# A change to a kernel

A Trainium2 kernel in Tile. Each change is traced through the code before it is run; then its result is given, and at the end why.

## The inputs

From the reference program:

~~~python
D_MODEL = 1024
BATCH = 1
SEQ = 2048
DEPTH = 1
DEC_BATCH = 8
DEC_SEQ = 1
PAST_LEN = 2048
PAGE_SIZE = 128
N_HEADS = 8
N_KV_HEADS = 2
HEAD_DIM = 64
GROUP = N_HEADS // N_KV_HEADS
ATTN_W = N_HEADS * HEAD_DIM
KV_W = N_KV_HEADS * HEAD_DIM
CONV_CH = D_MODEL - ATTN_W
MIX_W = ATTN_W + CONV_CH
IN_W = ATTN_W + 2 * KV_W + 2 * CONV_CH
CONV_WIDTH = 31
WINDOW = 128
BLOCK = 128
N_BUCKETS = 32
MAX_DISTANCE = WINDOW
N_META = 16
D_FF = 4 * D_MODEL
EPS = 1e-6
kernel_name = "hymba_swa_sink_conformer_conv_decoder_step"
_drawn_inputs = setup_inputs
def setup_inputs(seed: int = 0) -> dict:
    key = jax.random.key(seed)
    ks = jax.random.split(key, 20)
    f = jnp.float32
    nrm = lambda k, shape, sc: jax.random.normal(k, shape, f) * sc
    return {
        'x_prompt': nrm(ks[0], (BATCH, SEQ, D_MODEL), 1.0),
        'x_sample': nrm(ks[1], (DEC_BATCH, DEC_SEQ, D_MODEL), 1.0),
        'cache_k': nrm(ks[2], (DEPTH, DEC_BATCH, WINDOW, N_KV_HEADS, HEAD_DIM), 1.0),
        'cache_v': nrm(ks[3], (DEPTH, DEC_BATCH, WINDOW, N_KV_HEADS, HEAD_DIM), 1.0),
        'state_conv': nrm(ks[4], (DEPTH, DEC_BATCH, CONV_WIDTH - 1, CONV_CH), 0.5),
        'meta_tokens': nrm(ks[5], (N_META, D_MODEL), 1.0),
        'rel_bias': nrm(ks[6], (N_BUCKETS, N_HEADS), 0.5),
        'norm1_g': 1.0 + nrm(ks[7], (DEPTH, D_MODEL), 0.02),
        'w_in': nrm(ks[8], (DEPTH, D_MODEL, IN_W), D_MODEL ** -0.5),
        'attn_sinks': nrm(ks[9], (DEPTH, N_HEADS), 0.5),
        'conv_w': nrm(ks[10], (DEPTH, CONV_WIDTH, CONV_CH), CONV_WIDTH ** -0.5),
        'conv_b': nrm(ks[11], (DEPTH, CONV_CH), 0.02),
        'conv_ln_g': 1.0 + nrm(ks[12], (DEPTH, CONV_CH), 0.02),
        'conv_ln_b': nrm(ks[13], (DEPTH, CONV_CH), 0.02),
        'w_out': nrm(ks[14], (DEPTH, MIX_W, D_MODEL), MIX_W ** -0.5),
        'norm2_g': 1.0 + nrm(ks[15], (DEPTH, D_MODEL), 0.02),
        'w_up': nrm(ks[16], (DEPTH, D_MODEL, D_FF), D_MODEL ** -0.5),
        'w_down': nrm(ks[17], (DEPTH, D_FF, D_MODEL), D_FF ** -0.5),
        'norm_f_g': 1.0 + nrm(ks[18], (D_MODEL,), 0.02),
    }
def setup_inputs(seed=0):
    import zlib
    import numpy as np
    out = dict(_drawn_inputs(seed))
    spreads = {}
    factors = {'norm1_g': 2.726,
     'attn_sinks': 23.185,
     'conv_b': 3.195,
     'conv_ln_g': 15.09,
     'conv_ln_b': 39.698,
     'norm2_g': 9.615,
     'norm_f_g': 25.254}
    for name, (base, spread) in spreads.items():
        noise = np.random.default_rng([zlib.crc32(name.encode()), seed]).standard_normal(out[name].shape)
        drawn = base * np.exp(spread * noise) if base else spread * noise
        out[name] = __import__('jax').numpy.asarray(drawn.astype(out[name].dtype))
    for name, factor in factors.items():
        out[name] = (out[name] * factor).astype(out[name].dtype)
    return out
~~~

## The kernel

This version passes the check below.

~~~python
from contextlib import ExitStack
import concourse.bass as bass
import concourse.tile as tile
from concourse import mybir
from concourse.masks import make_identity
F32 = mybir.dt.float32
F32R = mybir.dt.float32r
AF = mybir.ActivationFunctionType
ALU = mybir.AluOpType
PSUM = bass.MemoryType.PSUM
D = 1024
SEQ = 2048
NMETA = 16
NSMP = 8
HD = 64
NH = 8
WIN = 128
CW = 31
EPS = 1e-6
NEG = -1.0e30
PT = [384, 448, 448, 448, 320]
BQ = [128, 112, 112, 112, 80]
NT = len(PT)
RT = [PT[i] + (NSMP if i == NT - 1 else 0) for i in range(NT)]
TI = [RT[i] + (NMETA if i == 0 else 0) for i in range(NT)]
OFF = [TI[i] - RT[i] for i in range(NT)]
XO = [8 * sum(TI[:i]) for i in range(NT)]
YO = [8 * sum(RT[:i]) for i in range(NT)]
TM = max(TI)
TS = max(TM, CW - 1 + TI[0])
EW = 384
S_IN, S_OUT, S_FF = 0, 14, 22
NSLAB_W = 86
G1, G2, GF, CWT, CB, LG, LB, SK, SKR = 0, 8, 16, 24, 148, 152, 156, 160, 168
NSMALL = 169
HR = [slice(0, HD), slice(HD, 2 * HD)]
STEP = "step"
class Background:
    def __init__(self, clock):
        self.clock = clock
        self.gens = []
    def add(self, gen, first=False):
        if first:
            self.gens.insert(0, gen)
        else:
            self.gens.append(gen)
        return gen
    def step(self, budget):
        t0 = self.clock[0]
        for g in list(self.gens):
            while True:
                if self.clock[0] - t0 >= budget:
                    return
                try:
                    r = next(g)
                except StopIteration:
                    self.gens.remove(g)
                    break
                if r is STEP:
                    break
    def drain(self, gens=None):
        while any(g in self.gens for g in gens) if gens is not None else self.gens:
            self.step(DRAIN)
def trunk(tc, x_in, w_all, smalls, rel, ck, cv, sconv, y_out, kv_out, ck_out, cv_out, up_out, us_out):
    nc = tc.nc
    with ExitStack() as ctx:
        cp = ctx.enter_context(tc.tile_pool(name="cp", bufs=1))
        tp = ctx.enter_context(tc.tile_pool(name="tp", bufs=NSLOT))
        tm = ctx.enter_context(tc.tile_pool(name="tm", bufs=NTMP))
        sl = ctx.enter_context(tc.tile_pool(name="sl", bufs=3))
        at = ctx.enter_context(tc.tile_pool(name="at", bufs=1))
        dr = ctx.enter_context(tc.tile_pool(name="dr", bufs=1, space=bass.MemoryType.DRAM))
        pm = ctx.enter_context(tc.tile_pool(name="pm", bufs=3, space=PSUM))
        pa = ctx.enter_context(tc.tile_pool(name="pa", bufs=2, space=PSUM))
        p1 = ctx.enter_context(tc.tile_pool(name="p1", bufs=1, space=PSUM))
        clock = [0.0]
        def dcost(ap, extra=0.0):
            n = 1
            for s in ap.shape[1:]:
                n *= s
            clock[0] += n / 960.0 + 0.07 + extra
        def tt(out, a, b, op):
            dcost(out)
            return nc.vector.tensor_tensor(out, a, b, op=op)
        def stt(out, a, s, b, op0, op1):
            dcost(out, 0.06)
            return nc.vector.scalar_tensor_tensor(out, a, s, b, op0=op0, op1=op1)
        def ts(out, a, s1, s2, op0, op1=None):
            dcost(out)
            if op1 is None:
                return nc.vector.tensor_scalar(out, a, s1, None, op0=op0)
            return nc.vector.tensor_scalar(out, a, s1, s2, op0=op0, op1=op1)
        def recip(out, a):
            dcost(out)
            clock[0] += out.shape[-1] * 0.0054
            return nc.vector.reciprocal(out, a)
        def act(out, a, f, bias=0.0, scale=1.0, accum_out=None):
            if accum_out is None:
                return nc.scalar.activation(out, a, f, bias=bias, scale=scale)
            return nc.scalar.activation(out, a, f, bias=bias, scale=scale, accum_out=accum_out)
        def cpy(out, a):
            return nc.scalar.copy(out, a)
        def f(ap):
            return ap.bitcast(F32)
        def slot(dt=F32):
            t = tp.tile([128, TS], dt, tag="t", name="t")
            return t
        def tmp(dt=F32):
            t = tm.tile([128, TM], dt, tag="m", name="m")
            return t
        def misc():
            t = p1.tile([128, 512], F32, tag="st", name="st")
            return t
        def mm(out, lhsT, rhs, start, stop):
            return nc.tensor.matmul(out, lhsT, rhs, start=start, stop=stop)
        sm = cp.tile([128, NSMALL], F32, name="sm")
        nc.sync.dma_start(sm, smalls)
        relt = tp.tile([128, TM], F32, tag="t", name="relt")
        nc.sync.dma_start(relt[:33, :8 + EW], rel)
        idn = cp.tile([128, 128], F32, name="idn")
        make_identity(nc, idn)
        one = tmp()
        nc.vector.memset(one[:, :128], 1.0)
        ones = cp.tile([128, 128], F32R, name="ones")
        nc.vector.tensor_copy(ones, one[:, :128])
        epst = cp.tile([128, 1], F32, name="epst")
        nc.vector.memset(epst, EPS)
        sq0 = cp.tile([128, 1], F32, name="sq0")
        act(sq0, epst, AF.Sqrt)
        bias = cp.tile([128, NH, 256], F32, name="bias")
        scr = dr.tile([128, NH, EW], F32, name="scr")
        slabs = []
        nslab_total = NT * NSLAB_W
        order = []
        native = set()
        pos = {"dma": 0, "split": 0}
        raws = {}
        split = {}
        def dma_slab():
            k = pos["dma"]
            if k >= len(order):
                return
            if k in native:
                tag = ("raw", "whi", "wlo")[k % 3]
                r = sl.tile([128, 8, 128], F32, tag=tag, name="wnat", bufs=NRAW if tag == "raw" else NSPL)
            else:
                r = sl.tile([128, 8, 128], F32, tag="raw", name="raw", bufs=NRAW)
            nc.sync.dma_start(r, w_all[order[k]].rearrange("p (k m) -> p k m", k=8))
            raws[k] = r
            pos["dma"] += 1
        def split_slab():
            k = pos["split"]
            if k >= len(order):
                return
            while pos["dma"] <= k:
                dma_slab()
            if k in native:
                split[k] = (raws.pop(k), None)
                pos["split"] += 1
                return
            r = raws.pop(k)
            hi = sl.tile([128, 8, 128], F32R, tag="whi", name="whi", bufs=NSPL)
            lo = sl.tile([128, 8, 128], F32R, tag="wlo", name="wlo", bufs=NSPL)
            cpy(hi, r)
            tt(lo, r, f(hi), ALU.subtract)
            split[k] = (hi, lo)
            pos["split"] += 1
        pend = []
        def flush():
            while pend:
                pend.pop(0)()
        bg = Background(clock)
        cur = [0]
        def pe_step(hi, lo, n, evac, budget, late=False, parts=1):
            k = cur[0]
            cur[0] += 1
            while pos["split"] <= min(k + LA, len(order) - 1):
                split_slab()
            while pos["dma"] < min(k + LA + 1 + NRAW, len(order)):
                dma_slab()
            flush_now = late
            if flush_now:
                flush()
            wh, wl = split.pop(k)
            ps = pm.tile([128, 512], F32, tag="mm", name="mm")
            o = ps[:, :n]
            seq = []
            if lo is None:
                seq = [(wh, hi, c) for c in range(8)]
            elif late:
                for c in range(8):
                    seq += [(wh, hi, c), (wh, lo, c), (wl, hi, c)]
            else:
                for c in range(8):
                    seq += [(wh, hi, c), (wh, lo, c)]
                seq += [(wl, hi, c) for c in range(8)]
            cut = [len(seq) * (p + 1) // parts for p in range(parts)]
            for j, (w, a, c) in enumerate(seq):
                mm(o, w[:, c, :], a[c], j == 0, j == len(seq) - 1)
                if j + 1 == cut[0]:
                    old = list(pend)
                    pend.clear()
                    for e in old:
                        e()
                if j + 1 in cut:
                    bg.step(budget / parts)
            pend.append(lambda: evac(ps))
        def colsum(a, n):
            hi = tmp(F32R)
            lo = tmp(F32R)
            cpy(hi[:, :n], a[:, :n])
            tt(lo[:, :n], a[:, :n], f(hi[:, :n]), ALU.subtract)
            ps = misc()
            mm(ps[:, :n], ones, hi[:, :n], True, False)
            mm(ps[:, :n], ones, lo[:, :n], False, True)
            return ps
        def norm_stats(chunks, n, ready=None):
            ssum = None
            prev = None
            for c in range(8):
                while ready is not None and not ready(c):
                    yield STEP
                sq = tmp()
                act(sq[:, :n], chunks[c][:, :n], AF.Square)
                yield
                if c == 0:
                    prev = sq
                elif c == 1:
                    ssum = tm.tile([128, TM], F32, tag="ss", name="ss", bufs=2)
                    tt(ssum[:, :n], prev[:, :n], sq[:, :n], ALU.add)
                else:
                    tt(ssum[:, :n], ssum[:, :n], sq[:, :n], ALU.add)
                yield
            ps = colsum(ssum, n)
            yield STEP
            rt = tmp()
            act(rt[:, :n], ps[:, :n], AF.Sqrt, bias=epst, scale=1.0 / D)
            rs = tm.tile([128, TM], F32, tag="rs", name="rs", bufs=2)
            recip(rs[:, :n], rt[:, :n])
            yield rs
        def run_stats(gen, box):
            for r in gen:
                if r is None or r is STEP:
                    yield r
                else:
                    box.append(r)
        def norm_split(chunks, n, gcol, hi, lo, ready=None):
            box = []
            yield from run_stats(norm_stats(chunks, n, ready), box)
            rs = box[0]
            prev = None
            if lo is None:
                for c in range(8):
                    h = slot()
                    stt(h[:, :n], chunks[c][:, :n], sm[:, gcol + c:gcol + c + 1], rs[:, :n], ALU.mult, ALU.mult)
                    hi.append(h)
                    yield
                return
            def fin(p):
                c, h = p
                tt(lo[c][:, :n], h[:, :n], f(hi[c][:, :n]), ALU.subtract)
            for c in range(8):
                h = tmp()
                stt(h[:, :n], chunks[c][:, :n], sm[:, gcol + c:gcol + c + 1], rs[:, :n], ALU.mult, ALU.mult)
                hi.append(slot(F32R))
                lo.append(slot(F32R))
                cpy(hi[c][:, :n], h[:, :n])
                yield
                if prev is not None:
                    fin(prev)
                    yield
                prev = (c, h)
            fin(prev)
        st = [dict() for _ in range(NT)]
        def load_x(i):
            ch = []
            for c in range(8):
                t = slot()
                (nc.sync if i == 0 else nc.gpsimd).dma_start(t[:, :TI[i]], x_in[:, XO[i] + c * TI[i]:XO[i] + (c + 1) * TI[i]])
                ch.append(t)
            return ch
        def norm1_gen(i):
            x = load_x(i)
            yield STEP
            st[i]["h1h"], st[i]["h1l"] = [], (None if i < NAT else [])
            yield from norm_split(x, TI[i], G1, st[i]["h1h"], st[i]["h1l"])
        hist = {}
        def win_alloc(i):
            n = TI[i]
            s = st[i]
            if i == 0:
                k0 = slot(F32R)
                k1 = slot(F32R)
                kl = slot(F32R)
                vt = slot()
                s["kh"], s["kl"], s["vt"], s["ko"] = [k0[:, :n], k1[:, :n]], kl[:, :n], vt[:, :n], 0
                s["u"] = []
                for c in range(4):
                    t = slot()
                    nc.vector.memset(t[:, :CW - 1], 0.0)
                    s["u"].append(t[:, :CW - 1 + n])
            else:
                kk = at.tile([128, 3, 128 + TM], F32R, tag="kk", name="kk")
                vt = at.tile([128, 128 + TM], F32, tag="vt", name="vt")
                s["kh"], s["kl"], s["vt"], s["ko"] = [kk[:, 0], kk[:, 1]], kk[:, 2], vt[:, :], 128
                s["kk"] = kk
                u = at.tile([128, 4, CW - 1 + TM], F32, tag="u", name="u")
                s["u"] = [u[:, c, :] for c in range(4)]
            s["q"] = {}
        def win_evac(i, m):
            n = TI[i]
            s = st[i]
            last = i == NT - 1
            if m < 8:
                c = m // 2
                if m % 2 == 0:
                    def ev(ps):
                        sg = tmp()
                        act(sg[:, :n], ps[:, :n], AF.Sigmoid)
                        s["sg"] = sg
                else:
                    def ev(ps):
                        u = s["u"][c]
                        if i > 0:
                            cpy(u[:, :CW - 1], st[i - 1]["uh"][:, c, :])
                        tt(u[:, CW - 1:CW - 1 + n], ps[:, :n], s["sg"][:, :n], ALU.mult)
                        if c == 0:
                            uh = at.tile([128, 4, CW - 1], F32, tag="uh", name="uh", bufs=2)
                            s["uh"] = uh
                        e = CW - 1 + OFF[i] + PT[i]
                        cpy(s["uh"][:, c, :], u[:, e - (CW - 1):e])
                        s.setdefault("udone", []).append(c)
                        if c == 3 and last:
                            nc.gpsimd.dma_start(up_out, s["uh"])
            elif m == 8:
                def ev(ps):
                    o = s["ko"]
                    if i > 0:
                        p = st[i - 1]["khist"]
                        cpy(s["kk"][:, :, :128], f(p))
                    for kv in range(2):
                        hr, xr = HR[kv], HR[1 - kv]
                        kh = s["kh"][kv][:, o:o + n]
                        cpy(kh[hr], ps[hr, :n])
                        cpy(kh[xr], ps[hr, :n])
                        tt(s["kl"][hr, o:o + n], ps[hr, :n], f(kh[hr]), ALU.subtract)
                    e = o + OFF[i] + PT[i]
                    if last:
                        e0 = OFF[i] + PT[i]
                        kvo = at.tile([128, 2, 128 + NSMP], F32, tag="kvo", name="kvo")
                        s["kvo"] = kvo
                        cpy(kvo[:, 0, :], ps[:, e0 - 128:e0 + NSMP])
                    else:
                        kn = at.tile([128, 3, 128], F32R, tag="khist", name="khist")
                        if i > 0:
                            cpy(kn, f(s["kk"][:, :, e - 128:e]))
                        else:
                            cpy(kn[:, 0, :], f(s["kh"][0][:, e - 128:e]))
                            cpy(kn[:, 1, :], f(s["kh"][1][:, e - 128:e]))
                            cpy(kn[:, 2, :], f(s["kl"][:, e - 128:e]))
                        s["khist"] = kn
            elif m == 9:
                def ev(ps):
                    o = s["ko"]
                    if i > 0:
                        cpy(s["vt"][:, :128], st[i - 1]["vhist"])
                    cpy(s["vt"][:, o:o + n], ps[:, :n])
                    e = o + OFF[i] + PT[i]
                    if last:
                        cpy(s["kvo"][:, 1, :], s["vt"][:, e - 128:e + NSMP])
                        nc.gpsimd.dma_start(kv_out, s["kvo"])
                    else:
                        vn = at.tile([128, 128], F32, tag="vhist", name="vhist")
                        cpy(vn, s["vt"][:, e - 128:e])
                        s["vhist"] = vn
            else:
                def ev(ps):
                    c = m - 10
                    for kv in range(2):
                        hr, xr = HR[kv], HR[1 - kv]
                        q = slot(F32R)
                        s["q"][kv * 4 + c] = q
                        act(q[hr, :n], ps[hr, :n], AF.Copy, scale=HD ** -0.5)
                        stt(q[xr, :n], ps[hr, :n], HD ** -0.5, f(q[hr, :n]), ALU.mult, ALU.subtract)
                    if last:
                        if c == 0:
                            qs = at.tile([128, NSMP, NH], F32, tag="qs", name="qs")
                            nc.vector.memset(qs, 0.0)
                            s["qs"] = qs
                        e = OFF[i] + PT[i]
                        for kv in range(2):
                            r = HR[kv]
                            act(s["qs"][r, :, kv * 4 + c], ps[r, e:e + NSMP], AF.Copy, scale=HD ** -0.5)
            return ev
        def win_step(i, m, budget):
            n = TI[i]
            s = st[i]
            if m == 0:
                win_alloc(i)
            pe_step([t[:, :n] for t in s["h1h"]], None if i < NAT else [t[:, :n] for t in s["h1l"]], n, win_evac(i, m), budget,
                    parts=PARTS1 if i == 1 else 1)
        def cat_alloc(i):
            ch = at.tile([128, 4, TM], F32R, tag="cah", name="cah")
            cl = at.tile([128, 4, TM], F32R, tag="cal", name="cal")
            st[i]["cah"], st[i]["cal"] = ch, cl
        def attn_gen(i, blocks):
            s = st[i]
            bq = BQ[i]
            for b in blocks:
                q0 = b * bq
                qc = OFF[i] + q0
                kc = s["ko"] + qc
                k0 = max(kc - 128, 0)
                na = kc - k0
                nk = na + bq
                vps = misc()
                nc.tensor.transpose(vps[:na, 0:128], s["vt"][:, k0:kc], idn)
                nc.tensor.transpose(vps[:bq, 128:256], s["vt"][:, kc:kc + bq], idn)
                yield STEP
                vh = at.tile([128, 2, 128], F32R, tag="vh", name="vh", bufs=2)
                vl = at.tile([128, 2, 128], F32R, tag="vl", name="vl", bufs=2)
                for j, r in ((0, na), (1, bq)):
                    cpy(vh[:r, j, :], vps[:r, j * 128:(j + 1) * 128])
                    tt(vl[:r, j, :], vps[:r, j * 128:(j + 1) * 128], f(vh[:r, j, :]), ALU.subtract)
                for kv in range(2):
                    hr = HR[kv]
                    sp = []
                    for c in range(4):
                        if c % 2 == 0:
                            t = pa.tile([128, 2, 256], F32, tag="s", name="s")
                            sp.append(t)
                        o = sp[-1][:bq, c % 2, :nk]
                        q = s["q"][kv * 4 + c]
                        mm(o, q[:, qc:qc + bq], s["kh"][kv][:, k0:k0 + nk], True, False)
                        mm(o, q[hr, qc:qc + bq], s["kl"][hr, k0:k0 + nk], False, True)
                    yield STEP
                    p = at.tile([128, 4, 256], F32, tag="p", name="p", bufs=NPB)
                    mx = at.tile([128, 4], F32, tag="mx", name="mx", bufs=2)
                    nm = at.tile([128, 4], F32, tag="nm", name="nm", bufs=2)
                    es = at.tile([128, 4], F32, tag="es", name="es", bufs=2)
                    dn = at.tile([128, 4], F32, tag="dn", name="dn", bufs=2)
                    rd = at.tile([128, 4], F32, tag="rd", name="rd", bufs=2)
                    b0 = 128 - na
                    for c in range(4):
                        h = kv * 4 + c
                        dcost(p[:, c, :nk], 0.06)
                        nc.vector.tensor_tensor_reduce(
                            out=p[:bq, c, :nk], in0=sp[c // 2][:bq, c % 2, :nk], in1=bias[:bq, h, b0:b0 + nk],
                            scale=1.0, scalar=sm[:bq, SK + h:SK + h + 1], op0=ALU.add, op1=ALU.max,
                            accum_out=mx[:bq, c:c + 1])
                    ts(nm[:bq], mx[:bq], -1.0, None, ALU.mult)
                    tt(es[:bq], sm[:bq, SK + kv * 4:SK + kv * 4 + 4], mx[:bq], ALU.subtract)
                    act(es[:bq], es[:bq], AF.Exp)
                    for c in range(4):
                        act(p[:bq, c, :nk], p[:bq, c, :nk], AF.Exp, bias=nm[:bq, c:c + 1], accum_out=dn[:bq, c:c + 1])
                    yield STEP
                    tt(dn[:bq], dn[:bq], es[:bq], ALU.add)
                    recip(rd[:bq], dn[:bq])
                    for c in range(4):
                        act(p[:bq, c, :nk], p[:bq, c, :nk], AF.Copy, scale=rd[:bq, c:c + 1])
                    yield STEP
                    pp = []
                    for j, (a, r) in enumerate(((0, na), (na, bq))):
                        t = pa.tile([128, 512], F32, tag="pt", name="pt")
                        for c in range(4):
                            nc.tensor.transpose(t[:r, c * bq:(c + 1) * bq], p[:bq, c, a:a + r], idn[:bq, :bq])
                        pp.append(t)
                    yield STEP
                    pts = []
                    for j, r in ((0, na), (1, bq)):
                        ph = at.tile([128, 512], F32R, tag=f"ph{j}", name=f"ph{j}")
                        pl = at.tile([128, 512], F32R, tag=f"pl{j}", name=f"pl{j}")
                        cpy(ph[:r, :4 * bq], pp[j][:r, :4 * bq])
                        pts.append((ph, pl, r))
                    for j, r in ((0, na), (1, bq)):
                        tt(pts[j][1][:r, :4 * bq], pp[j][:r, :4 * bq], f(pts[j][0][:r, :4 * bq]), ALU.subtract)
                    yield STEP
                    ot = misc()
                    o = ot[:, :4 * bq]
                    for j, (ph, pl, r) in enumerate(pts):
                        mm(o, vh[:r, j, :], ph[:r, :4 * bq], j == 0, False)
                        mm(o, vh[:r, j, :], pl[:r, :4 * bq], False, False)
                        mm(o, vl[:r, j, :], ph[:r, :4 * bq], False, j == 1)
                    yield STEP
                    ov = ot[hr, :4 * bq].rearrange("p (c q) -> p c q", c=4)
                    ch = s["cah"][hr, :, q0:q0 + bq]
                    cpy(ch, ov)
                    tt(s["cal"][hr, :, q0:q0 + bq], ov, f(ch), ALU.subtract)
                    yield
                s["adone"] = s.get("adone", 0) + 1
        def sample_gen(i):
            s = st[i]
            e = OFF[i] + PT[i]
            qs = s["qs"]
            kvo = s["kvo"]
            nq = NSMP * NH
            sbias = at.tile([nq, 129], F32, tag="sbias", name="sbias")
            a = scr[:]
            nc.gpsimd.dma_start(sbias, bass.AP(tensor=a.tensor, offset=a.offset + 127, ap=[[EW, nq], [1, 129]]))
            scs = misc()
            def cache(src, b):
                t = at.tile([128, 128], F32, tag="ckb", name="ckb", bufs=2)
                nc.gpsimd.dma_start(t, src[:, b * 128:(b + 1) * 128])
                return t
            kbs = [cache(ck, 0), cache(ck, 1)]
            for b in range(NSMP):
                yield STEP
                kb = kbs.pop(0)
                if 0 < b < NSMP - 1:
                    kbs.append(cache(ck, b + 1))
                mm(scs[:, b * NH:(b + 1) * NH], kb, qs[:, b, :], True, True)
                yield
            yield STEP
            sct = at.tile([128, nq], F32, tag="sct", name="sct")
            cpy(sct, scs[:, :nq])
            yield STEP
            ps = misc()
            nc.tensor.transpose(ps[:nq, :128], sct, idn)
            yield STEP
            srow = at.tile([nq, 129], F32, tag="srow", name="srow")
            cpy(srow[:, :128], ps[:nq, :128])
            yield STEP
            ps = misc()
            mm(ps[:nq, :NSMP], qs.rearrange("p b h -> p (b h)"), kvo[:, 0, 128:128 + NSMP], True, True)
            yield STEP
            dm = at.tile([nq, NSMP], F32, tag="dm", name="dm")
            nc.gpsimd.memset(dm, 1.0)
            nc.gpsimd.affine_select(out=dm, in_=dm, pattern=[[-NH, NSMP]], compare_op=ALU.is_ge, fill=0.0,
                                    base=0, channel_multiplier=1)
            nc.gpsimd.affine_select(out=dm, in_=dm, pattern=[[NH, NSMP]], compare_op=ALU.is_ge, fill=0.0,
                                    base=NH - 1, channel_multiplier=-1)
            yield STEP
            sself = at.tile([nq, NSMP], F32, tag="sself", name="sself")
            tt(sself, ps[:nq, :NSMP], dm, ALU.mult)
            nc.vector.tensor_reduce(srow[:, 128:129], sself, op=ALU.add, axis=mybir.AxisListType.X)
            mx = at.tile([nq, 4], F32, tag="smx", name="smx")
            tt(srow, srow, sbias, ALU.add)
            nc.vector.tensor_reduce(mx[:, 0:1], srow, op=ALU.max, axis=mybir.AxisListType.X)
            tt(mx[:, 0:1], mx[:, 0:1], sm[:nq, SKR:SKR + 1], ALU.max)
            ts(mx[:, 1:2], mx[:, 0:1], -1.0, None, ALU.mult)
            yield
            act(mx[:, 2:3], sm[:nq, SKR:SKR + 1], AF.Exp, bias=mx[:, 1:2])
            act(srow, srow, AF.Exp, bias=mx[:, 1:2], accum_out=mx[:, 3:4])
            yield STEP
            tt(mx[:, 3:4], mx[:, 3:4], mx[:, 2:3], ALU.add)
            recip(mx[:, 3:4], mx[:, 3:4])
            ts(srow, srow, mx[:, 3:4], None, ALU.mult)
            ts(sself, dm, srow[:, 128:129], None, ALU.mult)
            yield STEP
            ps = misc()
            nc.tensor.transpose(ps[:, 0:nq], srow[:, :128], idn[:nq, :nq])
            nc.tensor.transpose(ps[:NSMP, nq:2 * nq], sself, idn[:nq, :nq])
            nc.tensor.transpose(ps[:NSMP, 2 * nq:2 * nq + 128], kvo[:, 1, 128:128 + NSMP], idn)
            yield STEP
            pT = at.tile([128, nq], F32, tag="spT", name="spT")
            pS = at.tile([NSMP, nq + 128], F32, tag="spS", name="spS")
            cpy(pT, ps[:, 0:nq])
            cpy(pS, ps[:NSMP, nq:2 * nq + 128])
            yield STEP
            po = misc()
            vbs = [cache(cv, 0), cache(cv, 1)]
            for b in range(NSMP):
                yield STEP
                vb = vbs.pop(0)
                if 0 < b < NSMP - 1:
                    vbs.append(cache(cv, b + 1))
                mm(po[:, b * NH:(b + 1) * NH], vb, pT[:, b * NH:(b + 1) * NH], True, True)
                yield
            mm(po[:, nq:2 * nq], pS[:, nq:nq + 128], pS[:, 0:nq], True, True)
            yield STEP
            oc = at.tile([128, nq], F32, tag="soc", name="soc")
            cpy(oc, po[:, 0:nq])
            tt(oc, po[:, nq:2 * nq], oc, ALU.add)
            yield
            for kv in range(2):
                hr = HR[kv]
                ov = oc[hr].rearrange("p (b k c) -> p k c b", b=NSMP, k=2)[:, kv]
                ch = s["cah"][hr, :, e:e + NSMP]
                cpy(ch, ov)
                tt(s["cal"][hr, :, e:e + NSMP], ov, f(ch), ALU.subtract)
            yield
        def conv_gen(i):
            s = st[i]
            n = PT[i]
            r = RT[i]
            o = OFF[i]
            cvs = s["cvs"] = {}
            for c in range(4):
                if i == 0 and c in CPE:
                    continue
                while len(s.get("udone", [])) <= c:
                    yield STEP
                a = slot()
                u = s["u"][c]
                wc = CWT + c * CW
                ts(a[:, :n], u[:, o:o + n], sm[:, wc:wc + 1], sm[:, CB + c:CB + c + 1], ALU.mult, ALU.add)
                yield
                for k in range(1, CW):
                    stt(a[:, :n], u[:, o + k:o + k + n], sm[:, wc + k:wc + k + 1], a[:, :n], ALU.mult, ALU.add)
                    yield
                if i == NT - 1:
                    sct = tmp()
                    sc = sct[:, :NSMP * CW].rearrange("p (b k) -> p b k", b=NSMP)
                    nc.gpsimd.dma_start(sc[:, :, :CW - 1], sconv[:, c])
                    cpy(sc[:, :, CW - 1], u[:, CW - 1 + o + n:CW - 1 + o + n + NSMP])
                    nc.gpsimd.dma_start(us_out[:, c], sc)
                    prt = tmp()
                    pr = prt[:, :NSMP * CW].rearrange("p (b k) -> p b k", b=NSMP)
                    wv = sm[:, wc:wc + CW].unsqueeze(1).broadcast_to([128, NSMP, CW])
                    tt(pr, sc, wv, ALU.mult)
                    nc.vector.tensor_reduce(a[:, n:r], pr, op=ALU.add, axis=mybir.AxisListType.X)
                    ts(a[:, n:r], a[:, n:r], sm[:, CB + c:CB + c + 1], None, ALU.add)
                    yield
                cvs[c] = a
            while len(cvs) < 4:
                yield STEP
            su = tmp()
            tt(su[:, :r], cvs[0][:, :r], cvs[1][:, :r], ALU.add)
            yield
            tt(su[:, :r], su[:, :r], cvs[2][:, :r], ALU.add)
            yield
            tt(su[:, :r], su[:, :r], cvs[3][:, :r], ALU.add)
            yield STEP
            ps = colsum(su, r)
            yield STEP
            for c in range(4):
                stt(cvs[c][:, :r], ps[:, :r], -1.0 / 512, cvs[c][:, :r], ALU.mult, ALU.add)
                yield
            ssum = tm.tile([128, TM], F32, tag="ss", name="ss", bufs=2)
            prev = None
            for c in range(4):
                sq = tmp()
                act(sq[:, :r], cvs[c][:, :r], AF.Square)
                if c == 0:
                    prev = sq
                elif c == 1:
                    tt(ssum[:, :r], prev[:, :r], sq[:, :r], ALU.add)
                else:
                    tt(ssum[:, :r], ssum[:, :r], sq[:, :r], ALU.add)
                yield
            yield STEP
            ps = colsum(ssum, r)
            yield STEP
            rt = tmp()
            act(rt[:, :r], ps[:, :r], AF.Sqrt, bias=epst, scale=1.0 / 512)
            rs = tm.tile([128, TM], F32, tag="rs", name="rs", bufs=2)
            recip(rs[:, :r], rt[:, :r])
            yield
            s["cvh"], s["cvl"] = [], []
            zs = []
            for c in range(4):
                t = cvs[c]
                tt(t[:, :r], t[:, :r], rs[:, :r], ALU.mult)
                yield
            for c in range(4):
                t = cvs[c]
                z = tmp()
                sg = tmp()
                ts(z[:, :r], t[:, :r], sm[:, LG + c:LG + c + 1], sm[:, LB + c:LB + c + 1], ALU.mult, ALU.add)
                act(sg[:, :r], z[:, :r], AF.Sigmoid)
                tt(t[:, :r], z[:, :r], sg[:, :r], ALU.mult)
                yield
            while s.get("adone", 0) < PT[i] // BQ[i]:
                yield STEP
            for c in range(4):
                t = cvs[c]
                hi = slot(F32R)
                lo = slot(F32R)
                cpy(hi[:, :r], t[:, :r])
                s["cvh"].append(hi)
                s["cvl"].append(lo)
                yield
            for c in range(4):
                tt(s["cvl"][c][:, :r], cvs[c][:, :r], f(s["cvh"][c][:, :r]), ALU.subtract)
                yield
        def conv_pe_gen(i):
            s = st[i]
            n = RT[i]
            o = OFF[i]
            while "cvs" not in s:
                yield STEP
            for c in CPE:
                while len(s.get("udone", [])) <= c:
                    yield STEP
                u = s["u"][c]
                ps = pm.tile([128, 512], F32, tag="mm", name="cps")
                for k in range(CW):
                    j = CWT + c * CW + k
                    dg = slot()
                    act(dg[:, :128], idn, AF.Copy, scale=sm[:, j:j + 1])
                    mm(ps[:, :n], dg[:, :128], u[:, o + k:o + k + n], k == 0, k == CW - 1)
                    if k % PEK == PEK - 1:
                        yield STEP
                yield STEP
                a = slot()
                act(a[:, :n], ps[:, :n], AF.Identity, bias=sm[:, CB + c:CB + c + 1])
                s["cvs"][c] = a
                yield STEP
        def wout_step(i, m, budget):
            s = st[i]
            n = RT[i]
            hi = [s["cah"][:, c, :n] for c in range(4)] + [t[:, :n] for t in s["cvh"]]
            lo = [s["cal"][:, c, :n] for c in range(4)] + [t[:, :n] for t in s["cvl"]]
            if m == 0:
                s["x2"] = []
            xr = slot()
            c0 = XO[i] + m * TI[i] + OFF[i]
            nc.gpsimd.dma_start(xr[:, :n], x_in[:, c0:c0 + n])
            def ev(ps):
                tt(xr[:, :n], ps[:, :n], xr[:, :n], ALU.add)
                s["x2"].append(xr)
            pe_step(hi, lo, n, ev, budget)
        def norm2_gen(i):
            s = st[i]
            s["h2h"], s["h2l"] = [], []
            while "x2" not in s:
                yield STEP
            yield from norm_split(s["x2"], RT[i], G2, s["h2h"], s["h2l"], ready=lambda c: len(s["x2"]) > c)
        def up_step(i, fc, budget):
            s = st[i]
            n = RT[i]
            if fc % 8 == 0:
                s["hh"], s["hl"] = [], []
            def ev(ps):
                r = tmp()
                act(r[:, :n], ps[:, :n], AF.Relu)
                h = tmp()
                act(h[:, :n], r[:, :n], AF.Square)
                hh = slot(F32R)
                hl = slot(F32R)
                cpy(hh[:, :n], h[:, :n])
                tt(hl[:, :n], h[:, :n], f(hh[:, :n]), ALU.subtract)
                s["hh"].append(hh)
                s["hl"].append(hl)
            pe_step([t[:, :n] for t in s["h2h"]], [t[:, :n] for t in s["h2l"]], n, ev, budget)
        def down_step(i, g, d, budget):
            s = st[i]
            n = RT[i]
            def ev(ps):
                y = s["x2"][d]
                tt(y[:, :n], ps[:, :n], y[:, :n], ALU.add)
                if g == 3:
                    s["ydone"] = d + 1
            if d == 0:
                flush()
            pe_step([t[:, :n] for t in s["hh"]], [t[:, :n] for t in s["hl"]], n, ev, budget, late=d == 0)
        def final_gen(i):
            s = st[i]
            n = RT[i]
            s.setdefault("ydone", 0)
            box = []
            yield from run_stats(norm_stats(s["x2"], n, ready=lambda c: s["ydone"] > c), box)
            rs = box[0]
            for c in range(8):
                y = s["x2"][c]
                stt(y[:, :n], y[:, :n], sm[:, GF + c:GF + c + 1], rs[:, :n], ALU.mult, ALU.mult)
                nc.gpsimd.dma_start(y_out[:, YO[i] + c * n:YO[i] + (c + 1) * n], y[:, :n])
                yield
        def bias_gen():
            for h in range(NH):
                ps = misc()
                mm(ps[:, :EW], relt[:33, h:h + 1].broadcast_to([33, 128]), relt[:33, 8:8 + EW], True, True)
                yield STEP
                e = tmp()
                cpy(e[:, :EW], ps[:, :EW])
                nc.gpsimd.dma_start(scr[:, h, :], e[:, :EW])
                yield
            a = scr[:]
            nc.gpsimd.dma_start(bias, bass.AP(tensor=a.tensor, offset=a.offset + 127,
                                              ap=[[NH * EW - 1, 128], [EW, NH], [1, 256]]))
            yield
        def ff_budget(i, up):
            t = 24 * (RT[i] / 2400.0 + 0.0025)
            full = max(0.5, t - 1.2 - RT[i] / 960.0 - 0.2)
            nxt = PT[min(i + 1, NT - 1)]
            return min(full, FB * (0.24 * nxt + 16) / 64)
        ff_order = []
        for g in range(4):
            for c in range(8):
                ff_order.append(("u", g, c))
            for d in range(8):
                ff_order.append(("d", g, d))
        prog = []
        for m in range(14):
            prog.append(("in", 0, m))
        for m in range(8):
            prog.append(("in", 1, m))
        prog.append(("sync_bg",))
        for m in range(8):
            prog.append(("out", 0, m))
        prog.append(("n2", 0))
        for m in range(8, 14):
            prog.append(("in", 1, m))
        prog.append(("sync_n2", 0))
        for i in range(NT):
            last = i == NT - 1
            if not last:
                prog.append(("bg", i + 1))
            cut = 56 if i == NT - 2 else 64
            for k in range(cut):
                if k == 56 and i + 2 < NT:
                    prog.append(("n1", i + 2))
                prog.append(("ff", i) + ff_order[k])
            if not last:
                prog.append(("sync_bg",))
                if cut == 64:
                    prog.append(("fin", i))
                    prog.append(("n2", i + 1))
                for m in range(8):
                    prog.append(("out", i + 1, m))
                if cut == 56:
                    prog.append(("n2", i + 1))
                    for k in range(56, 64):
                        prog.append(("ff", i) + ff_order[k])
                    prog.append(("fin", i))
                if i + 2 < NT:
                    prog.append(("sync_n1", i + 2))
                    for m in range(14):
                        prog.append(("in", i + 2, m))
                prog.append(("sync_n2", i + 1))
            else:
                prog.append(("fin", i))
        for op in prog:
            if op[0] == "in":
                if op[1] < NAT:
                    native.add(len(order))
                order.append(S_IN + op[2])
            elif op[0] == "out":
                order.append(S_OUT + op[2])
            elif op[0] == "ff":
                _, i, t, g, k = op
                order.append(S_FF + g * 16 + (k if t == "u" else 8 + k))
        g0 = norm1_gen(0)
        next(g0)
        for _ in range(2):
            dma_slab()
        bg.add(g0)
        bg.drain()
        gens = {}
        cat_alloc(0)
        gens["n1"] = [bg.add(norm1_gen(1)), bg.add(bias_gen())]
        gens["conv"] = [bg.add(conv_gen(0))]
        started0 = False
        for op in prog:
            k = op[0]
            if k == "in":
                _, i, m = op
                if i == 2 and m == 0:
                    nc.gpsimd.dma_start(ck_out, ck)
                    nc.gpsimd.dma_start(cv_out, cv)
                if i == 1 and m == 0:
                    flush()
                    bg.drain(gens["n1"])
                    gens["conv"].append(bg.add(conv_pe_gen(0), True))
                    gens["attn"] = [bg.add(attn_gen(0, range(j, PT[0] // BQ[0], NS0)), True) for j in reversed(range(NS0))]
                win_step(i, m, 24 * (TI[i] / 2400.0) - 1.2 - 0.6)
            elif k == "out":
                _, i, m = op
                wout_step(i, m, ff_budget(i, False))
            elif k == "ff":
                _, i, t, g, c = op
                b = ff_budget(i, t == "u")
                if t == "u":
                    up_step(i, g * 8 + c, b)
                else:
                    down_step(i, g, c, b)
            elif k == "bg":
                i = op[1]
                flush()
                cat_alloc(i)
                gens["attn"] = [bg.add(attn_gen(i, range(j, PT[i] // BQ[i], NS1))) for j in range(NS1)]
                if i == NT - 1:
                    gens["attn"].append(bg.add(sample_gen(i)))
                gens["conv"] = [bg.add(conv_gen(i))]
            elif k == "sync_bg":
                flush()
                bg.drain(gens["attn"] + gens["conv"])
            elif k == "n1":
                gens["n1"] = [bg.add(norm1_gen(op[1]))]
            elif k == "sync_n1":
                bg.drain(gens["n1"])
            elif k == "n2":
                gens["n2"] = [bg.add(norm2_gen(op[1]))]
            elif k == "sync_n2":
                flush()
                bg.drain(gens["n2"])
            elif k == "fin":
                gens["fin"] = [bg.add(final_gen(op[1]))]
                if op[1] == NT - 1:
                    flush()
                    bg.drain()
NSLOT = 52
NTMP = 5
NRAW = 2
NSPL = 3
LA = 2
DRAIN = 1.5
FB = 1.3
NAT = 0
NS0 = 2
NS1 = 1
NPB = 2
PEK = 8
PARTS1 = 3
CPE = [3]
def _pack(inp):
    import numpy as np
    A = lambda n: np.asarray(inp[n], dtype=np.float32)
    xp, xs, meta = A("x_prompt")[0], A("x_sample")[:, 0], A("meta_tokens")
    cols = []
    p = 0
    for i in range(NT):
        parts = [xp[p:p + PT[i]]]
        if i == 0:
            parts.insert(0, meta)
        if i == NT - 1:
            parts.append(xs)
        t = np.concatenate(parts, 0)
        cols.append(t.T.reshape(8, 128, -1).transpose(1, 0, 2).reshape(128, -1))
        p += PT[i]
    x_in = np.concatenate(cols, 1)
    def slab(w):
        n = w.shape[1] // 128
        return w.reshape(8, 128, n, 128).transpose(2, 1, 0, 3).reshape(n, 128, 1024)
    heads = np.array([[c * 64 + np.arange(64), (c + 4) * 64 + np.arange(64)] for c in range(4)]).reshape(-1)
    w = A("w_in")[0]
    a0, b0 = 768, 1280
    order = []
    for c in range(4):
        order += [b0 + c * 128 + np.arange(128), a0 + c * 128 + np.arange(128)]
    order += [512 + np.arange(128), 640 + np.arange(128), heads]
    w_in = w[:, np.concatenate(order)]
    w_out = A("w_out")[0][np.concatenate([heads, 512 + np.arange(512)])]
    sl = [slab(w_in), slab(w_out)]
    up, dn = slab(A("w_up")[0]), A("w_down")[0]
    for g in range(4):
        sl += [up[g * 8:(g + 1) * 8], slab(dn[g * 1024:(g + 1) * 1024])]
    w_all = np.concatenate(sl, 0)
    fm = lambda v: v.reshape(-1, 128).T
    cw = A("conv_w")[0]
    sinks = A("attn_sinks")[0]
    skr = np.zeros((128, 1), np.float32)
    skr[:64, 0] = np.broadcast_to(sinks[None], (8, 8)).reshape(-1)
    smalls = np.concatenate([
        fm(A("norm1_g")[0]), fm(A("norm2_g")[0]), fm(A("norm_f_g")),
        cw.reshape(CW, 4, 128).transpose(2, 1, 0).reshape(128, -1),
        fm(A("conv_b")[0]), fm(A("conv_ln_g")[0]), fm(A("conv_ln_b")[0]),
        np.broadcast_to(sinks[None], (128, 8)), skr], 1)
    dist = 255 - np.arange(EW)
    dd = np.clip(dist, 0, 128)
    large = 16 + (np.log(np.maximum(dd, 1).astype(np.float32) / np.float32(16)) / np.float32(np.log(8.0))
                  * np.float32(16)).astype(np.int32)
    bucket = np.where(dd < 16, dd, np.minimum(large, 31))
    ok = (dist >= 0) & (dist <= 128)
    oh = np.zeros((33, EW), np.float32)
    oh[bucket[ok], np.nonzero(ok)[0]] = 1.0
    oh[32, ~ok] = NEG
    rel = np.concatenate([np.concatenate([A("rel_bias"), np.ones((1, 8), np.float32)], 0), oh], 1)
    ck = A("cache_k")[0].transpose(2, 3, 0, 1).reshape(128, 8 * 128)
    cv = A("cache_v")[0].transpose(1, 0, 2, 3).reshape(128, 8 * 128)
    sc = A("state_conv")[0].transpose(2, 0, 1).reshape(4, 128, 8, CW - 1).transpose(1, 0, 2, 3)
    return dict(x_in=x_in, w_all=w_all, smalls=smalls, rel=rel, ck=ck, cv=cv, sconv=sc)
_OUTS = [
    ("y_out", (128, 8 * sum(RT))), ("kv_out", (128, 2, 128 + NSMP)), ("ck_out", (128, 1024)),
    ("cv_out", (128, 1024)), ("up_out", (128, 4, CW - 1)), ("us_out", (128, 4, NSMP, CW)),
]
def build(shapes):
    import concourse.bacc as bacc
    nc = bacc.Bacc("TRN2", target_bir_lowering=False, num_devices=1)
    args = [nc.dram_tensor(n, s, F32, kind="ExternalInput").ap() for n, s in shapes.items()]
    args += [nc.dram_tensor(n, s, F32, kind="ExternalOutput").ap() for n, s in _OUTS]
    with tile.TileContext(nc) as tc:
        trunk(tc, *args)
    return nc
def kernel(**inputs):
    import numpy as np
    from concourse.bass_utils import run_bass_kernel_spmd
    arrays = {k: np.ascontiguousarray(v) for k, v in _pack(inputs).items()}
    nc = build({k: v.shape for k, v in arrays.items()})
    r = run_bass_kernel_spmd(nc, [arrays], core_ids=[0]).results[0]
    y = r["y_out"]
    yt = [y[:, YO[i]:YO[i] + 8 * RT[i]].reshape(128, 8, RT[i]).transpose(2, 1, 0).reshape(RT[i], D) for i in range(NT)]
    yt = np.concatenate(yt, 0)
    y_prompt = np.ascontiguousarray(yt[None, :SEQ])
    y_sample = np.ascontiguousarray(yt[SEQ:, None, :])
    kv = r["kv_out"]
    nkp = np.ascontiguousarray(kv[:, 0, :128].T.reshape(1, 1, 128, 2, HD))
    nvp = np.ascontiguousarray(kv[:, 1, :128].T.reshape(1, 1, 128, 2, HD))
    ncp = np.ascontiguousarray(r["up_out"].transpose(2, 1, 0).reshape(1, 1, CW - 1, 512))
    ko = r["ck_out"].reshape(2, HD, 8, 128).transpose(2, 3, 0, 1)
    vo = r["cv_out"].reshape(128, 8, 2, HD).transpose(1, 0, 2, 3)
    kn = kv[:, 0, 128:].T.reshape(8, 1, 2, HD)
    vn = kv[:, 1, 128:].T.reshape(8, 1, 2, HD)
    nks = np.ascontiguousarray(np.concatenate([ko[:, 1:], kn], 1)[None])
    nvs = np.ascontiguousarray(np.concatenate([vo[:, 1:], vn], 1)[None])
    ncs = np.ascontiguousarray(r["us_out"][..., 1:].transpose(2, 3, 1, 0).reshape(1, 8, CW - 1, 512))
    return y_prompt, y_sample, nkp, nvp, ncp, nks, nvs, ncs
~~~

## The check

Each version is built for the chip and then run in the instruction-level simulator with its race detector on. The run must end, and the outputs must be finite and agree with the reference within bounds. A version can fail by a data race, a semaphore race, a deadlock, NaN or inf, wrong values, a read of memory that it has not written, or a refusal by the build. The simulator fills memory that was never written with NaN and refuses most reads of bytes that still belong to an earlier tile. Tile gives a tile its slot at its first write; tiles of one tag take their slots in the order in which the code first writes them, while other ready work may be reordered; a deadlock over slots is found when the kernel is built.

## Change 1, to the kernel above

~~~diff
--- before.py
+++ after.py
@@ -119,10 +119,11 @@
         nc.sync.dma_start(relt[:33, :8 + EW], rel)
         idn = cp.tile([128, 128], F32, name="idn")
         make_identity(nc, idn)
-        one = tmp()
-        nc.vector.memset(one[:, :128], 1.0)
+        one = slot()
+        ones32 = one[:, :128]
+        nc.vector.memset(ones32, 1.0)
         ones = cp.tile([128, 128], F32R, name="ones")
-        nc.vector.tensor_copy(ones, one[:, :128])
+        nc.vector.tensor_copy(ones, ones32)
         epst = cp.tile([128, 1], F32, name="epst")
         nc.vector.memset(epst, EPS)
         sq0 = cp.tile([128, 1], F32, name="sq0")
@@ -217,6 +218,19 @@
         def norm_stats(chunks, n, ready=None):
             ssum = None
             prev = None
+            if chunks is st[0].get("x"):
+                ps = pm.tile([128, 512], F32, tag="mm", name="mst")
+                for c in range(8):
+                    sq = tmp()
+                    act(sq[:, :n], chunks[c][:, :n], AF.Square)
+                    mm(ps[:, :n], ones32, sq[:, :n], c == 0, c == 7)
+                    yield
+                rt = tmp()
+                act(rt[:, :n], ps[:, :n], AF.Sqrt, bias=epst, scale=1.0 / D)
+                rs = tm.tile([128, TM], F32, tag="rs", name="rs", bufs=2)
+                recip(rs[:, :n], rt[:, :n])
+                yield rs
+                return
             for c in range(8):
                 while ready is not None and not ready(c):
                     yield STEP
@@ -276,11 +290,12 @@
             ch = []
             for c in range(8):
                 t = slot()
-                (nc.sync if i == 0 else nc.gpsimd).dma_start(t[:, :TI[i]], x_in[:, XO[i] + c * TI[i]:XO[i] + (c + 1) * TI[i]])
+                q = nc.gpsimd if i > 1 else (nc.sync, nc.scalar)[c % 2] if i == 0 else nc.sync
+                q.dma_start(t[:, :TI[i]], x_in[:, XO[i] + c * TI[i]:XO[i] + (c + 1) * TI[i]])
                 ch.append(t)
             return ch
         def norm1_gen(i):
-            x = load_x(i)
+            x = st[i]["x"] = load_x(i)
             yield STEP
             st[i]["h1h"], st[i]["h1l"] = [], (None if i < NAT else [])
             yield from norm_split(x, TI[i], G1, st[i]["h1h"], st[i]["h1l"])
@@ -832,13 +847,16 @@
                 order.append(S_FF + g * 16 + (k if t == "u" else 8 + k))
         g0 = norm1_gen(0)
         next(g0)
+        g1 = norm1_gen(1)
+        next(g1)
+        bg.add(bias_gen())
         for _ in range(2):
             dma_slab()
         bg.add(g0)
         bg.drain()
         gens = {}
         cat_alloc(0)
-        gens["n1"] = [bg.add(norm1_gen(1)), bg.add(bias_gen())]
+        gens["n1"] = [bg.add(g1)]
         gens["conv"] = [bg.add(conv_gen(0))]
         started0 = False
         for op in prog:
@@ -901,7 +919,7 @@
 NS1 = 1
 NPB = 2
 PEK = 8
-PARTS1 = 3
+PARTS1 = 4
 CPE = [3]
 def _pack(inp):
     import numpy as np
~~~

### Trace

1. The hunks, in order.
 - Setup: `one` moves from tag "m" (pool tm, 5 buffers) to tag "t" (pool tp, 52 buffers). `ones32 = one[:, :128]` names its F32 view.
 - `norm_stats`: a branch for tile 0's input chunks. It uses one PSUM tile of tag "mm", one `tmp` per chunk, `rt`, and one "rs".
 - `load_x`: tile 0 alternates sync and scalar queues, tile 1 uses sync, later tiles use gpsimd.
 - `norm1_gen`: the list is also kept as `st[i]["x"]`.
 - Start-up: tile 1's eight loads and `bias_gen` move before the first drain.
 - `PARTS1` goes from 3 to 4.

2. Are `ones32` bytes written before use, and kept? `nc.vector.memset(ones32, 1.0)` fills columns 0..127 on all 128 partitions. The matmul `mm(ps[:, :n], ones32, sq[:, :n], c == 0, c == 7)` reads exactly those columns. The tile's release depends on all its accessors, so the slot stays until the eighth matmul of the first norm. No loop reads it later, because the branch is taken once (step 3). It costs one slot of 52 for a short time.

3. Who takes the branch? The test is `chunks is st[0].get("x")`, an identity test.
 - `x = st[i]["x"] = load_x(i)` binds the same list before `norm_split(x, ...)`, so tile 0's first norm takes it.
 - Tile 1's norm passes another list. `norm2_gen` and `final_gen` pass `s["x2"]`, created by `s["x2"] = []`, again other lists.
 - No other code uses the key "x". `get` cannot match through None, since chunks is never None.

4. Are the new operands legal, and is the sum right?
 - Both matmul operands are F32 in SBUF. Output is `ps[:, :n]` with n = TI[0] = 384 + 16 = 400, or 1600 bytes of a 2048-byte bank.
 - The Trainium skill's PSUM page has the first matmul of a group clear the written-bits and the rest accumulate. Here c = 0 starts, c = 1..6 add, c = 7 stops. A TensorE group in another bank, such as bias_gen's in "st", cannot clear these bits.
 - All 128 columns of ones put the column sum on every partition, as `colsum` does. The Sqrt uses `scale=1.0 / D` and `bias=epst`, then `recip`. The direct F32 product replaces a hi/lo split of the same sum, so no precision is given up.
 - `yield rs` is what `run_stats` appends, and `return` ends the generator before the old loop.

5. PSUM room: pm 3, pa two tags of 2, p1 1, eight banks in all, unchanged. At this time no `pe_step` has run, so `mst` is the only "mm" tile. Its read by `act(rt...)` frees it. No problem there.

6. Can `tmp` run short in the first drain? `bias_gen` is first in the list, g0 second. A bias trip makes `e`, copies, and sends it by DMA before yielding, so it needs nothing later. In the branch each `sq` is written and consumed before the yield. In `norm_split` at most `prev` and `h` are held. At most a few of 5 are live, and none waits on a tile written after it.

7. Does the single "st" bank tie `bias_gen` to g0? Head h: misc, matmul, `yield STEP`, then `cpy(e...)`. Between them g0 runs, but its branch asks for no misc tile. The eight heads therefore pass through the bank in turn. `relt` is filled by the sync DMA at setup and tracked, and the write of `scr` precedes the read by `bias` in code, with the same access pattern as before. That pattern's last element is 127 + 127·3071 + 7·384 + 255 = 393087, inside 128·8·384 = 393216.

8. Slots of tag "t" in the drain: relt 1, one 1, x0 8, x1 8, h1 of tile 0 16. Sum 34 of 52. No x1 load has to wait for a later release.

9. Slots during the 14 projection steps of tile 0: can the early x1 exhaust the tag?
 - h1 of tile 0: 16, until m = 13. `win_alloc(0)`: k0, k1, kl, vt and four u, 8. x1: 8.
 - Norm 1 of tile 1 adds two slots per chunk and frees one x chunk, so these 8 turn into 16.
 - Conv adds up to 3 outputs (c = 3 belongs to CPE).
 - q tiles come from evacuations of m = 10..12 before h1 of tile 0 is finished: 6.
 - Sum 16 + 8 + 16 + 3 + 6 = 49, and the eighth pair of h1 meets its last x chunk for one slot more at most. Even that fits, and q of m = 13 comes after h1 of tile 0 is released.
 - `one` and `relt` are already gone, so pressure is no higher than this.

10. `tmp` in that phase: `sg` held from an even m to the next odd m, one; norm 1 two at once, or `colsum`'s two; conv reaches `su` only with four outputs, and the fourth waits for `conv_pe_gen`, added later. At most 3 or 4 of 5.

11. The queues: scalar may issue plain DMAs, an HWDGE queue per the DMA page of the Trainium skill. Eight odd/even loads land in separate tiles, and each Square waits on its own tile through Tile's dependencies. Nothing relies on order between queues. The sync loads of x1 precede two slabs, whose buffers are free.

12. `PARTS1 = 4`: `seq` has 8·2 + 8 = 24 entries, cuts 6, 12, 18, 24. `old` evacuates at j = 5, then `bg.step(budget / 4)` runs four times. Start and stop stay at j = 0 and 23.

13. Does the shifted interleave lock the attention generators?
 - Budget for tile 1: 24·448/2400 − 1.8 = 2.68, so 0.67 per step against 0.89 before.
 - attn0 goes first and takes one stage. attn1 is skipped only if that stage costs at least the budget.
 - The score stage costs over 1.1 (four reductions of at least 144 columns) and the `pl` stage 2·(512/960 + 0.07) = 1.2: over both limits. The `vh` stage 0.41, the `rd` stage 0.17, and the output stage 512/960 + 0.07 = 0.603: under both.
 - So attn1 is skipped at the same stages of attn0, about two in six. It cannot stay parked on `vps` for a whole block while attn0 takes the next `vh`, which would be the cycle.

14. `conv_pe_gen` may now start at other points. `cps` takes one "mm" buffer; the current product and the pending one take two. `pend` is emptied before the first `bg.step`, so the third buffer is there. Each `dg` is consumed by its own matmul, one slot in code order. Tmps: `sg` 1, `su` 1, `colsum` 2, total 4 of 5. Slots: h1 16, window 8, q 8, conv 4, cvh/cvl 8, dg 1: 45.

15. Later, m = 8..13 with norm 2: h1 16, x2 8, h2 16, q 6, 46 slots. Whatever the pace, this is the ceiling, so the extra parts do not raise it.

16. Weighing. The riskiest new access is the F32 matmul on `ones32`; the memset of exactly that view, and release only after its last accessor, close it. The next risk is slot order under earlier loads and four parts; the counts of steps 8, 9, 13 and 14 leave room. No fault was found, so the forecast is a pass, with the remaining doubt on the scheduler's order around the shared "st" bank.

Verdict before the run: it passes the check (chance of passing: 85 in 100).

### Result

The version passed the check.

## Why change 1 passed

A near version deadlocked:

~~~text
DeadlockException: Deadlock detected!
Tile st_138 (needed by I-141, InstMatmult from kernel.py::115) is waiting for a slot of tag 'st' (without tag= or offset=, a tile's tag is its name) of pool 'p1' (bufs=1); all of that tag's slots are held by st_136.
Tile m_154 (needed by I-155, InstActivation from kernel.py::99) is waiting for a slot of tag 'm' (without tag= or offset=, a tile's tag is its name) of pool 'tm' (bufs=5); all of that tag's slots are held by m_139, m_142, m_145, m_148, m_151.
[cut]
~~~

From that version to this one:

~~~diff
--- before.py
+++ after.py
@@ -220,5 +220,5 @@
             prev = None
             if chunks is st[0].get("x"):
-                ps = misc()
+                ps = pm.tile([128, 512], F32, tag="mm", name="mst")
                 for c in range(8):
                     sq = tmp()
~~~

The tightest place is the first `bg.drain()`, where `bias_gen` and `g0` run together. `bias_gen` writes an "st" tile, whose tag has one buffer, and gives way at `yield STEP`. Its reader, `cpy(e[:, :EW], ps[:, :EW])`, comes only on its next turn. `g0` then runs its branch; its yields are plain, and `act` and `mm` do not advance `clock`, so all eight chunks are traced before that turn.

With `ps = misc()`, the near version's first matmul needed st_138 while st_136 (head 0 of `bias_gen`, the only `misc()` traced before it) held the slot. No `sq` could be released: m_139, m_142, m_145, m_148 and m_151 filled the five "m" slots and m_154 waited. The `cpy` that would free st_136 writes `e`, also an "m" tile, first written later in the code. The circle is closed.

`ps = pm.tile([128, 512], F32, tag="mm", name="mst")` breaks it. No `pe_step` has run, so an "mm" buffer is free, each matmul runs, each `sq` is released, and `e` gets its slot. The deciding rule, that tiles of one tag are first written in code order, comes from the stated check; the message shows the slots held and the tiles that wait for them.

On a chip. No chip run of this version is shown, and a pass in the simulator leaves that open.

The trace in hindsight. The forecast was right. Step 7 decided it: "its branch asks for no misc tile", with step 5 giving the free "mm" buffer and step 6 the release of each `sq`. The near run shows that this choice of tag is what keeps the build from the circle. Step 16 ranked the F32 matmul on `ones32` as the riskiest access, while the near failure lies in the slot order of steps 5 to 7. The build and run settle its remaining doubt about the shared "st" bank for this program; they show that the slots sufficed, but do not measure the counts of steps 8, 9, 14 and 15.

To carry over. When a new accumulation holds a PSUM tile across yields of interleaved generators, check whether another generator holds the only slot of that tag, and whether the instruction that frees it needs a slot of a tag that the accumulation's own inputs fill first.
